# A change to a kernel

A Trainium2 kernel in raw Bass. Each change is traced through the code before it is run; then its result is given, and at the end why.

## The inputs

From the reference program:

~~~python
D_MODEL = 1024
BATCH = 1
SEQ = 256
DEPTH = 2
GRID_W = 64
CTX_LEN = 256
N_MIXERS = 4
EPS = 1e-6
ROPE_THETA = 10000.0
Q_BLOCK = 128
FNET_GROUPS = 8
FNET_GROUP_DIM = D_MODEL // FNET_GROUPS
DIFF_HEAD_DIM = 64
DIFF_HEADS = D_MODEL // (2 * DIFF_HEAD_DIM)
HGRN_EXPAND = 128
HGRN_HEADS = D_MODEL // HGRN_EXPAND
HGRN_HEAD_V = D_MODEL // HGRN_HEADS
HGRN_FORGET_DIM = HGRN_HEADS * HGRN_EXPAND
HGRN_CHUNK = 64
GQA_HEAD_DIM = 128
GQA_Q_HEADS = D_MODEL // GQA_HEAD_DIM
GQA_KV_HEADS = 2
GQA_GROUP = GQA_Q_HEADS // GQA_KV_HEADS
D_FF = -(-8 * D_MODEL // (3 * 256)) * 256
N_FNET_LAYERS = len(range(0, DEPTH, N_MIXERS))
N_DIFF_LAYERS = len(range(1, DEPTH, N_MIXERS))
N_HGRN_LAYERS = len(range(2, DEPTH, N_MIXERS))
N_GQA_LAYERS = len(range(3, DEPTH, N_MIXERS))
DEPTH_2 = 1
N_META = 16
MLA_HEADS = 8
MLA_NOPE = 128
MLA_ROPE = 64
MLA_V = 128
MLA_Q_RANK = 256
MLA_KV_RANK = 256
MLA_WIDTH = MLA_HEADS * MLA_V
ROPE_BASE = 10000.0
NA_HEADS = 16
NA_HEAD_DIM = 64
def setup_inputs(seed=0):
    out = dict(first_inputs(seed))
    for name, value in second_inputs(seed + 1).items():
        if name != "x":
            out[name + "_2"] = value
    return out
def setup_inputs(seed=0):
    import zlib
    import numpy as np
    out = dict(_drawn_inputs(seed))
    spreads = {}
    factors = {'fnet_b_out': 7.473,
     'diff_q_gain': 8.0,
     'diff_k_gain': 8.0,
     'diff_lambda': 2.975,
     'diff_subln_gain': 5.308,
     'norm_w_2': 5.962,
     'q_lat_norm_w_2': 8.0,
     'kv_lat_norm_w_2': 8.0,
     'mla_qn_w_2': 8.0,
     'mla_qpe_w_2': 8.0,
     'mla_kn_w_2': 8.0,
     'mla_kpe_w_2': 8.0,
     'na_q_norm_w_2': 8.0,
     'na_k_norm_w_2': 8.0,
     'na_meta_bias_2': 3.872}
    for name, (base, spread) in spreads.items():
        noise = np.random.default_rng([zlib.crc32(name.encode()), seed]).standard_normal(out[name].shape)
        drawn = base * np.exp(spread * noise) if base else spread * noise
        out[name] = jnp.asarray(drawn.astype(out[name].dtype))
    for name, factor in factors.items():
        out[name] = (out[name] * factor).astype(out[name].dtype)
    return out
~~~

## The kernel

This version passes the check below. Parts that the changes do not touch are left out, as marked.

~~~python
import math
from contextlib import ExitStack
import numpy as np
import concourse.bass as bass
from concourse import mybir
F32 = mybir.dt.float32
F32R = mybir.dt.float32r
ACT = mybir.ActivationFunctionType
ALU = mybir.AluOpType
AX_X = mybir.AxisListType.X
P = 128
D = 1024
# ... lines 13 to 21 left out
DIFF_HEADS = 8
# ... lines 23 to 122 left out
    _group.update(first=len(ADA_SLABS), pairs_before=sum(x["n"] for x in ADA_GROUPS[:_g]))
# ... lines 124 to 132 left out
def build(nc, d, out):
    with ExitStack() as ctx:
        def sb(name, shape, dt=F32):
            return ctx.enter_context(nc.sbuf_tensor(name, shape, dt))
        def sem(name):
            return ctx.enter_context(nc.semaphore(name))
# ... lines 139 to 142 left out
        HW = L2 + L
        hh = sb("hh", [P, KD, HW], F32R)
# ... lines 145 to 256 left out
        def par_of(name, k=0, n=1):
            at = N_ADA + PAR_AT[name] + k
            return par[:, at:at + n]
        s_rows = sem("rows_landed")
        s_tab = sem("tables_landed")
        s_awake = sem("ones_for_awake_set")
        s_xin = [sem(f"{n}_landed") for n in ("x", "ctx", "meta_tokens")]
        s_four = sem("fourier_tables_landed")
        s_adaw = {n: sem(f"ada_slab_landed_{n}") for n in ADA_SLOTS}
        s_adau = sem("ada_slabs_used")
        s_zero = sem("condition_window_zeroed")
        s_tok = sem("token_rstd")
        s_second = sem("second_half_normed")
        s_halves = sem("halves_added_and_subtracted")
        s_f2d = sem("fnet_mixed")
        s_f2q = sem("fnet_sines_out")
        def sines(g):
            return sq[:].rearrange("p a n -> p (a n)")[:, g % 2 * 512:g % 2 * 512 + 2 * P - 2]
        landed = [sem(f"slab_landed_{i}") for i in range(RAW_SLOTS)]
        rounded = sem("half_rounded")
        split = sem("half_split")
        used = sem("half_used")
        s_turn = sem("turned")
        s_turn_v = sem("turned_out_dve")
        s_cond = sem("cond_ready")
        s_adac = sem("ada_group_copied")
        s_adat = sem("ada_group_turned")
        s_adal = [sem(f"ada_half_landed_{h}") for h in range(4)]
        s_am = sem("ada_products")
        s_asum = sem("ada_slab_summed")
        s_adav = sem("ada_pair_out")
        s_one = sem("window_of_ones_ready")
        s_lrow = sem("late_ada_rows_copied")
        s_lturn = sem("late_ada_rows_turned")
        s_mod = sem("modulation_ready")
        a_ch = sem("act_chain")
        v_ch = sem("dve_chain")
        s_sq = sem("norm_squared")
        s_sum = sem("norm_summed")
        s_added = sem("norm_squares_added")
        s_rstd = sem("norm_rstd")
        s_mul = sem("norm_scaled")
        s_hh = sem("norm_rounded")
        s_h = sem("norm_out")
        s_early = sem("unnormed_rows_rounded")
        s_rows2 = sem("unnormed_rows_split")
        s_gate1 = sem("first_gates_scaled")
        s_up1 = sem("first_ups_scaled")
        s_f1 = sem("fnet_inner")
        s_f1a = sem("fnet_inner_out_act")
        s_f1v = sem("fnet_inner_out_dve")
        s_f1s = sem("fnet_inner_scaled")
        s_f2 = sem("fnet_outer")
        s_f2a = sem("fnet_rounded")
        s_f2v = sem("fnet_split")
        s_opa = sem("outproj_biased")
        s_x = sem("x_updated")
        s_silu = sem("gate_silu")
        s_fin = sem("ffn_tile_complete")
        s_act = sem("act_written")
        s_ar = sem("act_rounded")
        s_as = sem("act_split")
        s_unit = sem("unit_done")
        s_usq = sem("unit_squared")
        s_usum = sem("unit_summed")
        s_urs = sem("unit_rstd")
        s_unrm = sem("unit_normed")
        s_ucp = sem("unit_copied")
        s_meta = sem("meta_values_summed")
        s_urdy = sem("unit_ready")
        s_sc = sem("scores_done")
        s_mx = sem("row_max")
        s_ex = sem("exp_done")
        s_w = sem("weights_ready")
        s_tr = sem("weights_turned")
        s_trc = sem("weights_copied")
        s_pv = sem("pv_done")
        s_osq = sem("o_squared")
        s_osum = sem("o_summed")
        s_ors = sem("o_rstd")
        s_on = sem("o_scaled")
        s_or = sem("o_rounded")
        s_os = sem("o_split")
        s_bias = sem("bias_ready")
        s_runs = sem("bias_runs_landed")
        s_side = sem("side_values_landed")
        s_gap = sem("gap_cleared")
        s_sides = sem("side_weights_cleared")
        s_part = sem("latent_part_added")
        s_fill = sem("latent_part_summed")
        s_metab = sem("meta_bias_landed")
        s_xt = sem("x_turned_by_tokens")
        s_xta = sem("x_turned_out_act")
        s_xtv = sem("x_turned_out_dve")
        s_top = sem("first_tokens_complete")
        s_third = sem("third_bank_complete")
        s_fov = sem("final_added")
        s_out = sem("out_stored")
        s_eps = sem("eps_written")
        def positive(eng, s, value):
            if type(value) is int and value <= 0:
                return
            eng.wait_ge(s, value)
        def raw_half(at):
            g, half = divmod(at, 2)
            v = raw[:, g % RAW_SLOTS, :]
            if G["ffn0_out"] <= g < G["ffn0_out"] + 11 or G["ffn1_out"] <= g < G["ffn1_out"] + 11 \
                    or g >= G["out2"]:
                return v[:, half * D:(half + 1) * D], D, 1
            if g == G["kpe"]:
                return v[:, half * 256:(half + 1) * 256], 256, 1
            k, n = (2, 768) if g in UQ_G else (2, 1024) if g in UKV_G else (KD, 256)
            v = v[:, 0:k * n].rearrange("p (k n) -> p k n", k=k)[:, :, half * n // 2:(half + 1) * n // 2]
            return v, k * n // 2, k
        def half_parts(at):
            v = raw_half(at)[0]
            g = at // 2
            if g == G["kpe"]:
                v = v.rearrange("p (k n) -> p k n", k=4)
                pair = bass.AP(tensor=v.tensor, offset=v.offset, ap=[v.ap[0], v.ap[1], [0, 2], v.ap[2]])
                return [(pair, lambda w: w[:, at % SPLIT_SLOTS, 0:512].rearrange("p (k c n) -> p k c n", k=4, c=2))]
            if g in UQ_G:
                heads = v.rearrange("p k (h n) -> p k h n", h=2)
                return [(heads[:, :, :, a:b], lambda w, a=a, b=b: w[:, at % SPLIT_SLOTS, 0:768]
                         .rearrange("p (k n) -> p k n", k=2)[:, :, 2 * a:2 * b]
                         .rearrange("p k (h n) -> p k h n", h=2)) for a, b in ((0, MLA_NOPE), (MLA_NOPE, MLA_NOPE + MLA_ROPE))]
            return [(v, lambda w: split_half(w, at))]
        def split_half(which, at):
            _, n, k = raw_half(at)
            v = which[:, at % SPLIT_SLOTS, 0:n]
            return v.rearrange("p (k n) -> p k n", k=k) if k > 1 else v
        def round_half(act, q, at):
            act.wait_ge(landed[at // 2 % RAW_SLOTS], 2 * (q - at) + 16 * (at // 2 // RAW_SLOTS + 1))
            positive(act, used, q - SPLIT_SLOTS + 1)
            for v, place in half_parts(at):
                ins = nc.scalar.activation(place(wh), v, ACT.Copy)
            ins.then_inc(rounded, 1)
        def split_low(dve, q, at):
            dve.wait_ge(rounded, q + 1)
            for v, place in half_parts(at):
                ins = nc.vector.tensor_tensor(place(wl), v, place(wh).bitcast(F32), ALU.subtract)
            ins.then_inc(split, 1)
        def load_slab(sp, g, at, src, k, n):
            positive(sp, split, 2 * (g - RAW_SLOTS + 1))
            for u in META_UNITS:
                if type(g) is int and u["q"] // 2 == g - RAW_SLOTS:
                    unit_done(sp, u)
            sp.dma_start(raw[:, at % RAW_SLOTS, 0:k * n].rearrange("p (k n) -> p k n", k=k),
                         src.rearrange("(k p) n -> p k n", p=P)).then_inc(landed[at % RAW_SLOTS], 16)
        def tile_of(which, at, k, n):
            return which[:, at % SPLIT_SLOTS, 0:k * n].rearrange("p (k n) -> p k n", k=k)
        def product(o, w_hi, w_lo, m_hi, m_lo, first, last, **kw):
            nc.tensor.matmul(o, w_hi, m_hi, start=first, stop=False, **kw)
            nc.tensor.matmul(o, w_hi, m_lo, start=False, stop=False, **kw)
            return nc.tensor.matmul(o, w_lo, m_hi, start=False, stop=last, **kw)
        def round_next(act, q, n=1):
            for h in range(q, q + n):
                if h + AHEAD < 2 * G["end"]:
                    round_half(act, h + AHEAD, h + AHEAD)
        def split_next(dve, q, n=1):
            for h in range(q, q + n):
                if h + AHEAD < 2 * G["end"]:
                    split_low(dve, h + AHEAD, h + AHEAD)
        def mod_parts(layer, n, ctx_too):
            sec = 0 if n == 0 else 3
            parts = [(lambda k: x_lat[:, k, :], 0, L, lambda k: gsc[:, layer, n, k, 0:1],
# ... lines 423 to 430 left out
        def early_round(act, k):
            act.wait_ge(s_x, X_OF["ffn1"] + k + 1)
            if k == 0:
                for m in range(KD):
                    nc.scalar.activation(hh[:, m, HW - 2:HW], shift_pair(m), ACT.Copy)
            nc.scalar.activation(hh[:, k, EARLY:HW - 2], x_lat[:, k, :], ACT.Copy,
                                 scale=gsc[:, 1, 1, k, 0:1]).then_inc(s_early, 1)
        def early_split(dve, k):
            dve.wait_ge(s_early, k + 1)
            if k == 0:
                for m in range(KD):
                    nc.vector.tensor_tensor(hl[:, m, HW - 2:HW], shift_pair(m), hh[:, m, HW - 2:HW].bitcast(F32),
                                            ALU.subtract)
            nc.vector.scalar_tensor_tensor(out=hl[:, k, EARLY:HW - 2], in0=x_lat[:, k, :],
                                           scalar=gsc[:, 1, 1, k, 0:1], in1=hh[:, k, EARLY:HW - 2].bitcast(F32),
# ... lines 446 to 451 left out
        NORMS = {
            "ffn0": (KD, D, mod_parts(0, 1, True), hh, hl),
            "diff": (KD, D, mod_parts(1, 0, True), hh, hl),
            "ffn1": (KD, D, mod_parts(1, 1, False), hh, hl),
            "second": (KD, D, [(lambda k: x_lat[:, k, :], 0, L, lambda k: par_of("norm_w", k), None),
                               (meta_of, L, N_META, lambda k: par_of("norm_w", k), None)],
                       hh, hl),
# ... lines 459 to 469 left out
        SUMS = {"ffn0": [(5, 0, NT)], "diff": [(0, 0, NT)], "ffn1": [(7, 0, L)],
                "second": [(0, 0, L2)], "lat": [(7, 0, L), (6, L, HW)]}
        GATHERED = ["ffn0", "diff", "ffn1", "second"]
# ... lines 473 to 710 left out
        def unit_tile(u, k):
            mh, ml = (ah, al) if "src" in u else (hh, hl)
# ... lines 713 to 860 left out
        ATT = {
            "diff": dict(heads=8, maps=2, keys=NT, scale=DIFF_DIM ** -0.5, pair=1, deep=3, ex=exd),
# ... lines 863 to 866 left out
        for name, a in ATT.items():
            a.update(name=name, steps=2 * a["heads"], s0=step_base, h0=head_base, g0=group_base, m0=map_base)
            a["groups"] = a["heads"] // a["pair"]
            step_base += a["steps"]
            head_base += a["heads"]
            group_base += a["groups"]
# ... lines 873 to 885 left out
        def att_pe(pe, a, tail, last_unit):
            for i in range(a["steps"] + 6):
# ... lines 888 to 895 left out
                        for j, (w, m) in enumerate(pairs):
                            ins = nc.tensor.matmul(ps[:, score_bank(a, i, c), 0:a["keys"]], w, m,
                                                   start=(j == 0), stop=(j == len(pairs) - 1))
                    ins.then_inc(s_sc, 1)
                if i % 2 == 1 and 0 <= (i - 5) // 2 < a["heads"]:
                    h = (i - 5) // 2
                    f = h // a["pair"]
                    pe.wait_ge(s_trc, a["s0"] + 2 * h + 2)
                    if h == 0:
                        pe.wait_ge(s_ucp, 16)
                    if h % a["pair"] == 0:
                        positive(pe, s_on, a["g0"] + f - 1)
                    part = P // a["pair"]
                    row = h % a["pair"] * part
                    plan = chunk_plan(a["keys"])
                    for j, (_, n) in enumerate(plan):
                        ins = nc.tensor.matmul(o_psum(a, f)[row:row + part, :], values_of(a, h, j, n),
                                               turned(a)[0:n, h % 2, j, :], start=(j == 0), stop=(j == len(plan) - 1))
                    ins.then_inc(s_pv, 1)
                if a["name"] == "diff" and i % 2 == 0 and 0 <= (i - 6) // 2 < a["heads"]:
                    sub_sum(pe, a, (i - 6) // 2)
                if 2 <= i < a["steps"] + 2:
                    j0 = i - 2
                    pe.wait_ge(s_w, a["s0"] + j0 + 1)
                    if j0 == 1:
                        pe.wait_ge(s_ucp, 16)
                    positive(pe, s_trc, a["s0"] + j0 - 1)
                    for j, (at, n) in enumerate(chunk_plan(a["keys"])):
                        ins = nc.tensor.transpose(ps[0:n, 4 + j0 % 2, j * P:(j + 1) * P],
                                                  a["ex"][:, j0 % a["deep"], 0, at:at + n], T["ident"])
                    ins.then_inc(s_tr, 1)
                if tail:
                    tail(i)
        def sub_sum(pe, a, h):
            pe.wait_ge(s_osq, h + 1)
            nc.tensor.matmul(ps[:, 6 + h % 2, L:2 * L], T["ones"], sq[:, h % 2, 0:L], start=True,
                             stop=True).then_inc(s_osum, 1)
        def att_act(act, link, a, last_unit):
            diff = a["name"] == "diff"
            for i in range(a["steps"] + 10):
                if i == 2:
                    units_act(act, link, last_unit, False)
                if i == a["steps"]:
                    round_next(act, last_unit[0]["q"] - 1, 2)
                if i < a["steps"]:
                    for c in range(a["maps"]):
                        act.wait_ge(s_mx, a["s0"] + i + 1)
                        src = ps[:, score_bank(a, i, c), 0:a["keys"]]
                        r = i % a["deep"]
                        if i >= a["deep"]:
                            act.wait_ge(s_tr, a["s0"] + i - a["deep"] + 1)
                        nc.scalar.activation(a["ex"][:, r, c, 0:a["keys"]], src, ACT.Exp,
                                             bias=nm[:, r, c:c + 1],
                                             accum_out=sm[:, r, c:c + 1]).then_inc(s_ex, 1)
                if 2 <= i < a["steps"] + 2:
                    j0 = i - 2
                    h, t = divmod(j0, 2)
                    act.wait_ge(s_tr, a["s0"] + j0 + 1)
                    if h >= 2:
                        act.wait_ge(s_pv, a["h0"] + h - 1)
                    full = [c for c in chunk_plan(a["keys"]) if c[1] == P]
                    ins = nc.scalar.activation(
                        turned(a)[:, h % 2, 0:len(full), t * P:(t + 1) * P],
                        ps[:, 4 + j0 % 2, 0:len(full) * P].rearrange("p (c n) -> p c n", c=len(full)), ACT.Copy)
                    if len(full) < len(chunk_plan(a["keys"])):
                        ins = nc.scalar.activation(turned(a)[0:N_META, h % 2, len(full), t * P:(t + 1) * P],
                                                   ps[0:N_META, 4 + j0 % 2, len(full) * P:(len(full) + 1) * P],
                                                   ACT.Copy)
                    ins.then_inc(s_trc, 1)
                if diff and i % 2 == 1 and 0 <= (i - 5) // 2 < a["heads"]:
                    h = (i - 5) // 2
                    act.wait_ge(s_pv, a["h0"] + h + 1)
                    positive(act, s_osum, h - 1)
                    nc.scalar.activation(sq[:, h % 2, 0:L], o_psum(a, h), ACT.Square).then_inc(s_osq, 1)
                if diff and i % 2 == 0 and 0 <= (i - 6) // 2 < a["heads"]:
                    h = (i - 6) // 2
                    act.wait_ge(s_osum, h + 1)
                    positive(act, s_on, h)
                    link(nc.scalar.activation(rstd[:, 1, 0:L], ps[:, 6 + h % 2, L:2 * L], ACT.Ln, bias=eps_c[:, 0:1],
                                              scale=1.0 / P))
# ... lines 976 to 982 stand in the diff
        def o_scaled(a, f):
            if a["name"] == "mla":
                return nrm[:, f % 2, 0:2 * L].rearrange("p (c n) -> p c n", c=2)
            return nrm[:, f % 2, 0:L]
        def o_round(act, a, f):
            act.wait_ge(s_on, a["g0"] + f + 1)
            nc.scalar.activation(o_out(a, f, hh), o_scaled(a, f), ACT.Copy).then_inc(s_or, 1)
        def o_split(dve, a, f):
            dve.wait_ge(s_or, a["g0"] + f + 1)
# ... lines 992 to 998 stand in the diff
                nc.gpsimd.tensor_tensor(o_out(a, f, hl), o_scaled(a, f), o_out(a, f, hh).bitcast(F32),
                                        ALU.subtract).then_inc(s_os, 1)
        def att_dve(dve, link, mark, a, last_unit):
            diff = a["name"] == "diff"
            n, deep, exp = a["keys"], a["deep"], a["ex"]
            def inverse(i):
                dve.wait_ge(s_ex, a["m0"] + (i + 1) * a["maps"])
                return mark(nc.vector.reciprocal(rc[:, i % deep, 0:a["maps"]], sm[:, i % deep, 0:a["maps"]]))
            def weights(i, inverted):
                j = i % deep
                dve.wait_ge(v_ch, inverted)
                if diff:
                    link(nc.vector.tensor_scalar(exp[:, j, 1, 0:n], exp[:, j, 1, 0:n], rc[:, j, 1:2], sml[:, 5:6],
                                                 ALU.mult, ALU.mult))
                    nc.vector.scalar_tensor_tensor(out=exp[:, j, 0, 0:n], in0=exp[:, j, 0, 0:n],
                                                   scalar=rc[:, j, 0:1], in1=exp[:, j, 1, 0:n],
                                                   op0=ALU.mult, op1=ALU.add).then_inc(s_w, 1)
                else:
                    nc.vector.tensor_scalar(exp[:, j, 0, 0:n], exp[:, j, 0, 0:n], rc[:, j, 0:1], None,
                                            ALU.mult).then_inc(s_w, 1)
            for i in range(a["steps"] + 10):
                if i == a["steps"] + 1:
                    split_next(dve, last_unit[0]["q"] - 1, 2)
                if i < a["steps"]:
                    dve.wait_ge(s_sc, a["s0"] + i + 1)
                if 1 <= i <= a["steps"] and not diff:
                    inverted = inverse(i - 1)
                if i < a["steps"]:
                    b = score_bank(a, i, 0)
                    nc.vector.tensor_reduce(nm[:, i % deep, 0:a["maps"]], ps[:, b:b + a["maps"], 0:n], AX_X,
                                            ALU.max, negate=True).then_inc(s_mx, 1)
                if 1 <= i <= a["steps"]:
                    if diff:
                        inverted = inverse(i - 1)
                    weights(i - 1, inverted)
                if diff:
                    if i % 2 == 1 and 0 <= (i - 7) // 2 < a["groups"]:
                        f = (i - 7) // 2
                        dve.wait_ge(s_ors, f + 1)
                        positive(dve, s_os, a["g0"] + f - 1)
# ... lines 1039 to 1044 stand in the diff
                    if rest == 0 and 0 <= f < a["groups"]:
                        dve.wait_ge(s_pv, a["h0"] + a["pair"] * (f + 1))
                        positive(dve, s_os, a["g0"] + f - 1)
                        nc.vector.tensor_tensor(nrm[:, f % 2, 0:L], o_psum(a, f), mg[:, f, :],
                                                ALU.mult).then_inc(s_on, 1)
                    f, rest = divmod(i - per - 5, per)
                    if rest == 0 and 0 <= f < a["groups"]:
                        o_split(dve, a, f)
        A_MLA = ATT["mla"]
        MLA_STEPS, MLA_S0, MLA_M0, MLA_G0, MLA_H0 = (A_MLA[x] for x in ("steps", "s0", "m0", "g0", "h0"))
        def mla_pe(pe, tail):
            for i in range(MLA_STEPS + 4):
                if i < MLA_STEPS:
                    f, t = divmod(i, 2)
                    q = slice(t * P, (t + 1) * P)
                    if i >= 2:
                        pe.wait_ge(s_ex, MLA_M0 + 2 * (i - 1))
                    for c in range(2):
                        nc.tensor.matmul(ps[:, (i % 2) * 2 + c, 0:L2], qn[:, 2 * f + c, q], kn[:, 2 * f + c, :],
                                         start=True, stop=False)
                    for c in range(2):
                        r = slice(64 * c, 64 * c + 64)
                        ins = nc.tensor.matmul(ps[:, (i % 2) * 2 + c, 0:L2], qp[r, f, q], kp[r, :],
                                               start=False, stop=True)
                    ins.then_inc(s_sc, 1)
                if 2 <= i < MLA_STEPS + 2:
                    j0 = i - 2
                    pe.wait_ge(s_w, MLA_S0 + j0 + 1)
                    if j0 >= 2:
                        pe.wait_ge(s_trc, MLA_S0 + j0 - 1)
                    for c in range(2):
                        for j in range(2):
                            at = c * (PAIR + N_META) + j * P
                            nc.tensor.transpose(ps[:, 4 + j0 % 2, (2 * c + j) * P:(2 * c + j + 1) * P],
                                                exm[:, j0 % 3, at:at + P], T["ident"])
                if i % 2 == 0 and 0 <= (i - 4) // 2 < 4:
                    f = (i - 4) // 2
                    pe.wait_ge(s_trc, MLA_S0 + 2 * f + 2)
                    if f >= 1:
                        pe.wait_ge(s_on, MLA_G0 + f)
                    for c in range(2):
                        o, head = ps[:, 6, c * L:(c + 1) * L], slice((2 * f + c) * P, (2 * f + c + 1) * P)
                        for j in range(2):
                            nc.tensor.matmul(o, mv[:, j, head], wT2[:, c, j, :],
                                             start=(j == 0), stop=False)
                        ins = nc.tensor.matmul(o, mv[0:32 + N_META, 2, head], wTm, start=False, stop=True)
                    ins.then_inc(s_pv, 1)
                if 2 <= i < MLA_STEPS + 2:
                    if j0 >= 1:
                        pe.wait_ge(s_trc, MLA_S0 + j0)
                    nc.tensor.transpose(ps[0:32 + N_META, 7, 0:P], exm[:, j0 % 3, L:L2 + 2 * N_META], T["ident"])\
                        .then_inc(s_tr, 1)
                tail(i)
        def mla_act(act):
            for i in range(MLA_STEPS + 5):
                if i < MLA_STEPS:
                    act.wait_ge(s_mx, MLA_S0 + i + 1)
                    if i >= 3:
                        act.wait_ge(s_tr, MLA_S0 + i - 2)
                    for c in range(2):
                        nc.scalar.activation(exm[:, i % 3, c * PAIR:c * PAIR + L2], ps[:, (i % 2) * 2 + c, 0:L2],
                                             ACT.Exp, bias=nm[:, i % 3, c:c + 1],
                                             accum_out=sm[:, i % 3, c:c + 1]).then_inc(s_ex, 1)
                if 2 <= i < MLA_STEPS + 2:
                    j0 = i - 2
                    f, t = divmod(j0, 2)
                    act.wait_ge(s_tr, MLA_S0 + j0 + 1)
                    if f >= 1:
                        act.wait_ge(s_pv, MLA_H0 + f)
                    nc.scalar.activation(wT2[:, :, :, t * P:(t + 1) * P],
                                         ps[:, 4 + j0 % 2, :].rearrange("p (c j n) -> p c j n", c=2, j=2), ACT.Copy)
                    nc.scalar.activation(wTm[:, t * P:(t + 1) * P], ps[0:32 + N_META, 7, 0:P],
                                         ACT.Copy).then_inc(s_trc, 1)
                if i % 2 == 0 and 0 <= (i - 6) // 2 < 4:
                    o_round(act, A_MLA, (i - 6) // 2)
        def mla_dve(dve, link, mark):
            for r in range(3):
                link(nc.vector.memset(exm[:, r, L2:PAIR], 0.0))
            for i in range(MLA_STEPS + 6):
                if i < MLA_STEPS:
# ... lines 1125 to 1135 left out
                if i % 2 == 1 and 0 <= (i - 5) // 2 < 4:
                    f = (i - 5) // 2
                    dve.wait_ge(s_pv, MLA_H0 + f + 1)
                    positive(dve, s_os, MLA_G0 + f - 1)
                    nc.vector.tensor_tensor(o_scaled(A_MLA, f), ps[:, 6, :].rearrange("p (c n) -> p c n", c=2),
                                            mg[:, 2 * f:2 * f + 2, :], ALU.mult).then_inc(s_on, 1)
                if i % 2 == 1 and 0 <= (i - 7) // 2 < 4:
                    o_split(dve, A_MLA, (i - 7) // 2)
        A_NA = ATT["na"]
        NA_STEPS, NA_S0, NA_M0, NA_G0, NA_H0 = A_NA["steps"], A_NA["s0"], A_NA["m0"], A_NA["g0"], A_NA["h0"]
# ... lines 1146 to 1153 left out
        def latent_part(pe, g, k):
# ... lines 1155 to 1163 left out
            a_h, a_l = hh[:, k, at:at + P], hl[:, k, at:at + P]
# ... lines 1165 to 1258 left out
        def na_dve(dve, link, mark):
            nc.vector.memset(wTs[0:112, :, :], 0.0).then_inc(s_sides, 1)
            dve.wait_ge(s_gap, 2)
            for i in range(NA_STEPS + 6):
# ... lines 1263 to 1288 left out
                if i % 2 == 1 and 0 <= (i - 5) // 2 < 8:
                    f = (i - 5) // 2
                    dve.wait_ge(s_pv, NA_H0 + f + 1)
                    if f >= 2:
                        dve.wait_ge(s_os, NA_G0 + f - 1)
                    nc.vector.tensor_tensor(nrm[:, f % 2, 0:L], ps[:, 6, 0:L], ng[:, f, :],
                                            ALU.mult).then_inc(s_on, 1)
                if i % 2 == 1 and 0 <= (i - 7) // 2 < 8:
                    o_split(dve, A_NA, (i - 7) // 2)
                for k in ROUND_AT.get(i - 1, ()):
                    split_next(dve, OUT_Q + k)
        def outproj_part(pe, q, m, ks, n, first_wait):
            pe.wait_ge(split, q + 1)
            for k in ks:
                first_wait(k)
                product(ps[:, m % 4, 0:n], tile_of(wh, q, KD, P)[:, k, :], tile_of(wl, q, KD, P)[:, k, :],
                        hh[:, k, 0:n], hl[:, k, 0:n], k == 0, False)
        def outproj_pe(pe, halves, n, base, norm, first_wait, between=None, before=()):
            for m, q in enumerate(halves):
# ... lines 1308 to 1311 left out
                for k in range(KD):
# ... lines 1313 to 1316 left out
                    ins = product(ps[:, m % 4, 0:n], whv[:, k, :], wlv[:, k, :], hh[:, k, 0:n], hl[:, k, 0:n],
# ... lines 1318 to 1324 left out
        X_OF = {"ffn0": X_FNET, "diff": X_FFN0, "ffn1": X_DIFF, "second": X_FFN1}
# ... lines 1326 to 1329 left out
        def _(sp):
# ... lines 1331 to 1384 left out
            def ffn_out_all(layer, g0):
                for s in range(3):
                    ffn_out(layer, g0 + s, s, g0 + s)
                with sp.Fori(0, 2) as i:
                    for j in range(4):
                        ffn_out(layer, g0 + 3 + j + i * 4, i * 4 + 3 + j, g0 + 3 + j)
# ... lines 1391 to 1437 left out
        def _(pool):
# ... lines 1439 to 1471 left out
            for name in ("diff", "ffn1", "second"):
                squares_added(pool, name)
                if name == "diff":
                    heads_split(pool, ATT["diff"])
# ... lines 1476 to 1484 left out
            pool.wait_ge(s_on, ATT["mla"]["g0"] + ATT["mla"]["groups"])
# ... lines 1486 to 1514 left out
        def _(act):
# ... lines 1516 to 1553 left out
            for g in range(KD):
# ... lines 1555 to 1567 left out
                nc.scalar.activation(by_column(hh[:, g, 0:NT]), by_row(mixed[:, g % 2, :]), ACT.Copy).then_inc(s_f2a, 1)
# ... lines 1569 to 1590 left out
            def ffn_out(layer, g0, n, norm):
                q0 = 2 * g0
# ... lines 1593 to 1602 left out
                nc.scalar.activation(hh[:, 0, 0:n], big[:, 21 * n:22 * n], ACT.Copy).then_inc(s_ar, 1)
# ... lines 1604 to 1631 left out
            ffn_out(0, G["ffn0_out"], NT, "diff")
            units_act(act, link, DIFF_UNITS[:-1])
            att_act(act, link, ATT["diff"], DIFF_UNITS[-1:])
# ... lines 1635 to 1686 left out
        def _(dve):
# ... lines 1688 to 1705 left out
            for gain, scale in (("dq", ATT["diff"]["scale"]), ("qn", ATT["mla"]["scale"]),
# ... lines 1707 to 1796 left out
            def outer_low(g):
                dve.wait_ge(s_f2a, g + 1)
                dve.wait_ge(s_f2d, g + 1)
                nc.vector.tensor_tensor(by_column(hl[:, g, 0:NT]), by_row(mixed[:, g % 2, :]),
                                        by_column(hh[:, g, 0:NT].bitcast(F32)), ALU.subtract).then_inc(s_f2v, 1)
# ... lines 1802 to 1864 left out
            def ffn_out(layer, g0, n, norm):
                q0 = 2 * g0
# ... lines 1867 to 1880 left out
                nc.vector.tensor_tensor(hl[:, 0, 0:n], big[:, 21 * n:22 * n], hh[:, 0, 0:n].bitcast(F32),
# ... lines 1882 to 1947 left out
            ffn_out(0, G["ffn0_out"], NT, "diff")
            dve.wait_ge(s_tab, 16)
            units_dve(dve, link, mark, DIFF_UNITS[:-1])
            att_dve(dve, link, mark, ATT["diff"], DIFF_UNITS[-1:])
# ... lines 1952 to 2023 left out
        def _(pe):
# ... lines 2025 to 2104 left out
            def fnet_dense(k):
                pe.wait_ge(s_f2v, k + 1)
                for m in range(4):
                    if k == 0:
                        pe.wait_ge(split, m + 1)
                    ins = product(ps[:, m, 0:NT], tile_of(wh, m, KD, P)[:, k, :], tile_of(wl, m, KD, P)[:, k, :],
                                  hh[:, k, 0:NT], hl[:, k, 0:NT], k == 0, k == KD - 1)
# ... lines 2112 to 2158 left out
            for m in range(4, KD):
# ... lines 2160 to 2162 left out
                for k in range(KD):
                    ins = product(ps[:, m % 4, 0:NT], tile_of(wh, q, KD, P)[:, k, :], tile_of(wl, q, KD, P)[:, k, :],
                                  hh[:, k, 0:NT], hl[:, k, 0:NT], k == 0, k == KD - 1)
# ... lines 2166 to 2191 left out
            def half_ffn(q, at, n, bank, h_base=None, between=None):
                order = [(m, k) for m in range(2) for k in range(KD)] if h_base is None else \
                    [(m, k) for k in range(KD) for m in range(2)]
                for m, k in order:
# ... lines 2196 to 2201 left out
                    ins = product(ps[:, bank + m, 0:n], tile_of(wh, at + m, KD, P)[:, k, :],
                                  tile_of(wl, at + m, KD, P)[:, k, :], hh[:, k, 0:n], hl[:, k, 0:n], k == 0,
# ... lines 2204 to 2221 left out
            def ffn_out(layer, g0, n, norm, awake):
                q0 = 2 * g0
# ... lines 2224 to 2233 left out
                for m in range(KD):
                    c = slice(m * P, (m + 1) * P)
                    for k in (20, 21):
                        at = (q0 + k) % SPLIT_SLOTS
                        high, low = (ah[:, 0, 0:n], al[:, 0, 0:n]) if k == 20 else \
                            (hh[:, 0, 0:n], hl[:, 0, 0:n])
# ... lines 2240 to 2271 left out
            ffn_out(0, G["ffn0_out"], NT, "diff", (3, 9))
            pe.wait_ge(s_x, X_FFN0 + KD)
            pe.wait_ge(s_tab, 16)
            units_pe(pe, DIFF_UNITS[:-1], BASE["diff"])
            pe.wait_ge(s_urdy, 16)
            pe.wait_ge(s_ucp, 14)
            steps = ATT["diff"]["steps"]
            diff_out = [2 * G["diff_out"] + m for m in range(KD)]
            def head_split(k):
                pe.wait_ge(s_os, k + 1)
            def diff_tail(i):
                for m in {steps + 1: (0, 1), steps + 3: (2,), steps + 4: (3,)}.get(i, ()):
                    pe.wait_ge(s_ex, ATT["diff"]["maps"] * steps)
                    outproj_part(pe, diff_out[m], m, range(5), L, head_split)
            att_pe(pe, ATT["diff"], diff_tail, lambda: units_pe(pe, DIFF_UNITS[-1:]))
# ... lines 2287 to 2289 left out
            def unnormed_half(at, bank):
                pe.wait_ge(split, at + 2)
                for k in range(KD):
                    pe.wait_ge(s_rows2, k + 1)
                    n = slice(EARLY, HW)
                    for m in range(2):
                        ins = product(ps[:, bank + m, 0:EARLY_W], tile_of(wh, at + m, KD, P)[:, k, :],
                                      tile_of(wl, at + m, KD, P)[:, k, :], hh[:, k, n], hl[:, k, n], k == 0,
# ... lines 2298 to 2351 left out
            def out_half(k):
                q = OUT_Q + k
                pe.wait_ge(split, q + 1)
                if k >= 8:
                    pe.wait_ge(s_os, NA_G0 + k - 8 + 1)
                for t in range(2):
                    at = (L2 + t * P) if k < 8 else t * P
                    a_h, a_l = hh[:, k % 8, at:at + P], hl[:, k % 8, at:at + P]
# ... lines 2360 to 2413 left out
~~~

## The check

Each version is built for the chip and then run in the instruction-level simulator with its race detector on. The run must end, and the outputs must be finite and agree with the reference within bounds. A version can fail by a data race, a semaphore race, a deadlock, NaN or inf, wrong values, a read of memory that it has not written, or a refusal by the build. The simulator fills memory that was never written with NaN and refuses most reads of bytes that still belong to an earlier tile.

## Change 1, to the kernel above

~~~diff
--- before.py
+++ after.py
@@ -976,7 +976,7 @@
                     nc.scalar.activation(rstd[:, 0, 0:L], rstd[:, 1, 0:L], ACT.Exp, scale=-0.5)\
                         .then_inc(s_ors, 1)
                 f, rest = divmod(i - (8 if diff else 2 * a["pair"] + 4), 2 * a["pair"])
-                if rest == 0 and 0 <= f < a["groups"] and not diff:
+                if rest == 0 and 0 <= f < a["groups"] and (not diff or f == a["groups"] - 1):
                     o_round(act, a, f)
         def o_out(a, f, which):
             return which[:, 2 * f:2 * f + 2, L2:L2 + L] if a["name"] == "mla" else which[:, f, 0:L]
@@ -992,7 +992,7 @@
             nc.vector.tensor_tensor(o_out(a, f, hl), o_scaled(a, f), o_out(a, f, hh).bitcast(F32),
                                     ALU.subtract).then_inc(s_os, 1)
         def heads_split(pool, a):
-            for f in range(a["groups"]):
+            for f in range(a["groups"] - 1):
                 pool.wait_ge(s_on, a["g0"] + f + 1)
                 nc.gpsimd.tensor_copy(o_out(a, f, hh), o_scaled(a, f)).then_inc(s_or, 1)
                 pool.wait_ge(s_or, a["g0"] + f + 1)
@@ -1039,6 +1039,9 @@
                         nc.vector.scalar_tensor_tensor(out=nrm[:, f % 2, 0:L], in0=o_psum(a, f),
                                                        scalar=subg[:, 0:1], in1=rstd[:, 0, 0:L],
                                                        op0=ALU.mult, op1=ALU.mult).then_inc(s_on, 1)
+                        if f == a["groups"] - 1:
+                            dve.wait_ge(s_os, a["g0"] + f)
+                            o_split(dve, a, f)
                 else:
                     per = 2 * a["pair"]
                     f, rest = divmod(i - per - 3, per)
~~~

### Trace

1. Hunks in order.
   - `att_act`: the `o_round` guard now also admits diff with `f == groups - 1`. Touches `nrm`, `hh[:, 7, 0:L]`, waits on `s_on`, increments `s_or`.
   - `heads_split` (Pool): the loop shrinks to `groups - 1`. It touches `s_on`, `s_or`, `s_os`, `hh`, `hl`.
   - `att_dve`, diff branch: after the last `s_on` increment, a wait on `s_os` and an `o_split`, which writes `hl[:, 7, 0:L]` and increments `s_os`.

2. Constants. Diff has heads 8, pair 1, so groups 8 and steps 16. It is the first entry of `ATT`, and `head_split` waits on plain `k + 1`, so g0 is 0. Act runs i = 0..25. `divmod(i - 8, 2)` gives f = 0 at i = 8, f = 3 at i = 14, f = 7 at i = 22; only the last satisfies the guard. Pool now does f = 0..6. Each head is handled exactly once, and the totals remain 8 on `s_or` and 8 on `s_os`. The count closes.

3. Can the new DVE waits deadlock? DVE reaches f = 7 at i = 21. It waits `s_ors >= 8` (Act i = 20) and `s_os >= 6`, writes `nrm[:, 1, 0:L]`, and raises `s_on` to 8. It then waits `s_os >= 7`, which Pool's f = 6 supplies, and inside `o_split` waits `s_or >= 8`. Act's i = 21 issues no diff work (`(21 - 5) // 2` is 8, out of range), and i = 22 waits only `s_on >= 8`, already issued. No cycle; PE's `head_split` with k up to 4 in the tail needs only Pool's first five heads.

4. Data of head 7. `o_round` reads `nrm[:, 1, 0:L]` after `s_on >= 8` and writes `hh[:, 7, 0:L]` in F32R. `o_split` waits `s_or >= 8`, then reads both and writes `hl[:, 7, 0:L]`. The older PE reads of these `hh`/`hl` columns for the q/k/v units precede the last `s_pv` on PE's queue, whose matmuls complete in program order by the Trainium skill's TensorE page, and Act and DVE are both downstream of that `s_pv`. Operands are SBUF tensors legal on Act and DVE. The value of head 7 is computed as before, with rounding on Act as in the other attentions.

5. Is `s_os` still unambiguous? Pool supplies increments 1..7. DVE's increment follows `dve.wait_ge(s_os, a["g0"] + f)`, that is 7. So the DVE increment is always the eighth, and a wait for k + 1 with k up to 6 is met by Pool alone. That added line closes it.

6. Is `s_or` equally safe, now that it has two incrementers? Pool per head:
   - `pool.wait_ge(s_on, a["g0"] + f + 1)`
   - `nc.gpsimd.tensor_copy(...).then_inc(s_or, 1)`
   - `pool.wait_ge(s_or, a["g0"] + f + 1)`
   
   First trip: wait 1 after increment 1. Middle trip f = 3: wait 4. Last trip f = 6: wait 7, meant for Pool's own copy of head 6. Act's increment for head 7 comes after `act.wait_ge(s_on, 8)` and nothing else in `o_round`.

7. What orders Act's increment behind Pool's seventh? `s_on` reaches 8 from DVE's f = 7 multiply. Before that multiply DVE waits `positive(dve, s_os, a["g0"] + f - 1)`, which is `s_os >= 6`: head 5 split, hence only `s_or >= 6`. The `s_os >= 7` wait comes after the multiply and does not hold back its `s_on` increment. Other Act waits: `s_osum` for head 7 comes through PE from Act's square; `positive(act, s_on, h)` asks `s_on >= 7`, which DVE's multiply of head 6 gives, not Pool's copy. PE's tail waits reach `s_os >= 5` at most through k = 4. None covers Pool's copy of head 6.

8. Concrete schedule: `s_or` = 6, Pool's copy of head 6 is delayed or in flight, and DVE finishes head 7 (slot 1, free since head 5 was split). Act rounds head 7 and makes `s_or` 7. Pool's wait for 7 can be met by that increment instead of its own copy's. The subtract could then read `hh[:, 6, 0:L]` before the copy has landed. Per the Trainium skill's GPSIMD page, completion does not hold back the next Pool instruction; whether same-core partitions save the data does not matter to the semaphore: two unordered increments can meet one wait.

9. Remaining: DVE's `s_or >= 8` needs all eight increments and is sound. MLA's rounds on Act come later and count from 9. Reuse of `nrm` after diff by the next norm lies partly in omitted lines; it is not judged.

10. Weighing. Values likely come out right on the usual timing, and `s_os` was guarded, but `s_or` was not: Act's increment is unordered with Pool's wait for 7. The forecast is a semaphore race on `norm`-independent `s_or` ("o_rounded"), ranked above the conditional data race on `hh[:, 6]` that follows from it.

Verdict before the run: it fails with a semaphore race (chance of passing: 10 in 100).

### Result

The version failed with a semaphore race.

~~~text
SemaphoreRace: Activation (I-1806) increments semaphore 194:o_rounded from 7 to 8 and is not ordered after Pool (I-706)'s wait for it >= 7, which can be met by Pool (I-704) (incremented it to 7) and also by this update: on hardware the wait may pass after either.
~~~

## Trying a fix

Steps 6 to 8 found this fault. Activation I-1806 is the head 7 round taking o_rounded from 7 to 8; Pool I-706 is the wait for 7; Pool I-704 is the head 6 copy. Activation needs an order behind Pool's wait, which s_os at 7 supplies.

~~~diff
--- before.py
+++ after.py
@@ -978,4 +978,6 @@
                 f, rest = divmod(i - (8 if diff else 2 * a["pair"] + 4), 2 * a["pair"])
                 if rest == 0 and 0 <= f < a["groups"] and (not diff or f == a["groups"] - 1):
+                    if diff:
+                        act.wait_ge(s_os, a["g0"] + f)
                     o_round(act, a, f)
         def o_out(a, f, which):
~~~

Pool's seventh s_os increment follows its wait for s_or at 7, so Act's increment now comes after that wait. DVE cannot supply the seventh: its own waits for s_os at 7 and s_or at 8. Pool's head 6 needs only s_on at 7, so no cycle forms. Counts stay at 8. The small remaining risk is an unprinted reader or writer of nrm, hh or hl that the first message hid. Chance of passing: 92 in 100.

The patched version passed the check.

The run confirms that the patch cures the race in the simulator; it was not run on a chip. "Activation needs an order behind Pool's wait" is too strict: order after the seventh `s_or` increment would do. "Pool's head 6 needs only s_on at 7" omits its `pool.wait_ge(s_or, a["g0"] + f + 1)`, met by its own copy. Given up is any overlap of Act's head 7 round with Pool's head 6 split.

## Why change 1 failed

A wait for at least a count is safe from an increment it did not count if that increment is ordered after the wait or after the increments counted; here Act's was ordered after neither, and the message itself says the hardware wait may pass after either. Before the change, the guard `and not diff` left every diff increment to Pool. Damage on a chip is unclear: Pool's copy and subtract cover the same partitions, so each core reads what it wrote itself.

The trace in hindsight. The forecast was right. Steps 7 and 8 decided it, and they hold. The message records Act's increment as 7 to 8; step 8's schedule, with Act making the seventh, is the other order and was not run. Step 2's g0 of 0 was inferred, since the initial `group_base` is left out; the wait at 7 fits it. Step 9 left the later reuse of `nrm` open because of omitted lines, and the pass settles that only for the simulator. The conditional data race on `hh[:, 6]` named in step 10 cannot arise in the patched version: Act raises `s_or` only after Pool's subtract of head 6.

To carry over. When an iteration of a loop moves to another engine but keeps a shared semaphore, take every wait on that semaphore and check that each increment it does not count is ordered after the wait or after the increments it counts. A guard on a different semaphore placed after the releasing increment does not do this.
